# A change to a kernel

A Trainium2 kernel in raw Bass. Each change is traced through the code before it is run; then its result is given, and at the end why.

## The inputs

From the reference program:

~~~python
D_MODEL = 1024
BATCH = 1
SEQ = 512
DEPTH = 2
CHUNK = 64
HEAD_DIM = 64
ROT_DIM = HEAD_DIM // 4
ROPE_THETA = 500000.0
N_HEADS_A = 6
N_HEADS_B = 5
N_HEADS_C = 5
WIDTH_A = N_HEADS_A * HEAD_DIM
WIDTH_B = N_HEADS_B * HEAD_DIM
WIDTH_C = N_HEADS_C * HEAD_DIM
MIX_WIDTH = WIDTH_A + WIDTH_B + WIDTH_C
IDX_HEADS = 8
IDX_DIM = 64
TOPK_MAX = 256
PREV_CHUNKS = 8
BAND = (PREV_CHUNKS + 1) * CHUNK
REL_CLIP = 128
Q_BLOCK = 128
N_BRANCH = 3
FFN_HIDDEN = -(-8 * D_MODEL // (3 * 256)) * 256
RMS_EPS = 1e-6
FORGET_BIAS_LO = 2.0
FORGET_BIAS_HI = 6.0
SPLIT_SIZES = (WIDTH_A, WIDTH_A, WIDTH_A, IDX_HEADS * IDX_DIM, IDX_DIM, IDX_HEADS,
               3 * WIDTH_B, 3 * WIDTH_C, N_HEADS_C, N_BRANCH * D_MODEL)
IN_WIDTH = sum(SPLIT_SIZES)
CTX_LEN = 256
GRID_W = 64
POOL_WIDTH = 512
POOL_WINDOWS = (2, 4, 8, 16)
POOL_GROUPS = len(POOL_WINDOWS)
POOL_GC = POOL_WIDTH // POOL_GROUPS
N_HEADS = 4
V_DIM = 2 * HEAD_DIM
QK_WIDTH = N_HEADS * 2 * HEAD_DIM
ROPE_BASE = 10000.0
def setup_inputs(seed=0):
    out = dict(first_inputs(seed))
    for name, value in second_inputs(seed + 1).items():
        if name != "x":
            out[name + "_2"] = value
    return out
def setup_inputs(seed=0):
    import zlib
    import numpy as np
    out = dict(_drawn_inputs(seed))
    spreads = {}
    factors = {'ada_b': 3.679,
     'norm1_g': 4.099,
     'rel_bias': 3.373,
     'g_mix_2': 7.047,
     'g_mlp_2': 3.836,
     'lam_q2_2': 5.216,
     'g_subln_2': 8.0}
    for name, (base, spread) in spreads.items():
        noise = np.random.default_rng([zlib.crc32(name.encode()), seed]).standard_normal(out[name].shape)
        drawn = base * np.exp(spread * noise) if base else spread * noise
        out[name] = __import__('jax').numpy.asarray(drawn.astype(out[name].dtype))
    for name, factor in factors.items():
        out[name] = (out[name] * factor).astype(out[name].dtype)
    return out
~~~

## The kernel

This version passes the check below. Parts that the changes do not touch are left out, as marked.

~~~python
from contextlib import ExitStack, contextmanager
import numpy as np
import concourse.bass as bass
from concourse import mybir
from concourse.alu_op_type import AluOpType as ALU
F32 = mybir.dt.float32
F32R = mybir.dt.float32r
BF16 = mybir.dt.bfloat16
I32 = mybir.dt.int32
ACT = mybir.ActivationFunctionType
AX = mybir.AxisListType
P = 128
D = 1024
KT = D // P
T = 512
TT = T // P
TC = 256
TA = TC + T
HD = 64
CHUNK = 64
EPS = 1e-6
NEG = -1.0e30
TAKEN = -3.0e38
TOPK = min(256, T // 4)
HA, HB, HC, HI = 6, 5, 5, 8
WA, WB, WC = HA * HD, HB * HD, HC * HD
OQA, OKA, OVA = 0, WA, 2 * WA
OQI = 3 * WA
OKI = OQI + HI * HD
OWI = OKI + HD
OB = OWI + HI
OC = OB + 3 * WB
OF = OC + 3 * WC
OG = OF + HC
INW = OG + 3 * D
FFN = -(-8 * D // 768) * 256
TILES = ([OQA + P * i for i in range(6)] + [OQI + P * i for i in range(4)] + [OKI]
# ... lines 38 to 40 left out
REL = 128
NH2 = 4
POOLW = 512
WINDOWS = (2, 4, 8, 16)
INW2 = 2048
DFF = 4 * D
DEPTH = 2
PAD = 8
UPAD = TA + 4 * PAD
REL_ROW = 512
SLOT = 9 * 2 * P
CREDIT = 4096
class Progress:
    def __init__(self, nc, sem, engine=None, step=1):
        self.sem, self.step, self.steps = sem, step, 0
        self.count = CREDIT
        (engine or nc.sync).sem_inc(sem, self.count)
    def after(self, instruction):
        instruction.then_inc(self.sem, self.step)
        self.builder.waiting.pop(id(self.engine), None)
        self.count = self.count + self.step
        self.steps += self.step
        return (self, self.count, self.steps)
class Buffer:
    def __init__(self, writer):
        self.writer, self.last = writer, []
class Builder:
    def __init__(self, nc, plan):
        self.nc, self.plan, self.n_loops = nc, plan, 0
        self.ctx = ExitStack()
        self.marks = []
        self.counters, self.seen, self.waiting = [], {}, {}
        self.pe = self.counter("pe_done", nc.tensor)
        self.act = self.counter("act_done", nc.scalar)
        self.dve = self.counter("dve_done", nc.vector)
        self.pool = self.counter("pool_done", nc.gpsimd)
        self.held = self.ctx.enter_context(nc.semaphore("held"))
    def counter(self, name, engine=None, step=1):
        c = Progress(self.nc, self.ctx.enter_context(self.nc.semaphore(name)), engine, step)
        c.engine, c.builder = engine, self
        self.counters.append(c)
        return c
    def wait(self, engine, *tokens):
        for token in tokens:
            if token is None:
                continue
            if isinstance(token, list):
                self.wait(engine, *token)
                continue
            counter, count, steps = token
            key = (id(engine), id(counter))
            if steps is not None and key in self.seen and self.seen[key] >= steps:
                continue
            waiting = self.waiting.setdefault(id(engine), set())
            if not isinstance(count, int) and id(counter) in waiting:
                self.hold(engine)
                waiting.clear()
            engine.wait_ge(counter.sem, count)
            waiting.add(id(counter))
            if not isinstance(count, int) and engine not in (self.nc.tensor, self.nc.scalar):
                self.hold(engine)
                waiting.clear()
            if steps is not None:
                self.seen[key] = steps
    def mark(self, name):
        self.marks.append((name, self.nc.next_id()))
    def hold(self, engine):
        engine.sem_inc(self.held, 1)
    def acquire(self, buffer):
        self.wait(buffer.writer, *buffer.last)
# ... lines 111 to 129 left out
        before = [b.last for b in buffers]
# ... lines 131 to 134 left out
            for (c, count, _), d in zip(start, delta):
                if d:
                    c.count = count + i * d
            carried = []
            for b, end in zip(buffers, ends):
                if end is not None:
                    b.last = [(start[n][0], start[n][1] + i * delta[n] + (off - delta[n]), start[n][2] + off - delta[n])
                              for n, off in end] + earlier.get(id(b), [])
                else:
                    b.last = list(b.last)
                carried.append(b.last)
            yield i
            found = [c.steps - s for c, _, s in start]
            now = []
            for b, was in zip(buffers, carried):
                now.append(None if b.last is was else
                           [(at[id(c)], steps - start[at[id(c)]][2]) for c, _, steps in b.last])
            self.plan[key] = {"delta": found, "ends": now}
        for (c, count, steps), d in zip(start, found):
            c.count = count + trips * d
            c.steps = steps + trips * d
        for b, end, was in zip(buffers, now, before):
            b.last = was if end is None else [
                (start[n][0], start[n][1] + (trips - 1) * found[n] + off,
                 start[n][2] + (trips - 1) * found[n] + off) for n, off in end]
        self.seen = seen
def before_loop(tokens):
    return [(c, count, None) for c, count, _ in tokens]
def dyn(ap, index):
    if isinstance(index, int):
        return ap[:, index]
    got = ap[:, bass.ds(index, 1)]
    if len(got.shape) == 3:
        return got.rearrange("p a n -> p (a n)")
    return got
def program(nc, plan, a, n_first=2, n_second=2):
    b = Builder(nc, plan)
    tensor, vector, scalar, gpsimd, sync = nc.tensor, nc.vector, nc.scalar, nc.gpsimd, nc.sync
    pe, act, dve, pool = b.pe, b.act, b.dve, b.pool
    names = {}
    def sb(scope, name, shape, dt=F32):
        names[name] = names.get(name, 0) + 1
        if names[name] > 1:
            name = f"{name}_{names[name]}"
        return scope.enter_context(nc.sbuf_tensor(name, shape, dt))
    top = b.ctx
    X = sb(top, "x", [P, KT, TA])
    raw = sb(top, "raw_weights", [P, 2, SLOT])
    whi = sb(top, "weights_hi", [P, 2, SLOT], F32R)
    wlo = sb(top, "weights_lo", [P, 2, SLOT], F32R)
    cst = sb(top, "constants", [P, 6, P])
    ident, perm, meanm, dup, dupperm, sel = (cst[:, n, :] for n in range(6))
    identb = sb(top, "identity_bf16", [P, P], BF16)
    causal = sb(top, "causal_bf16", [P, P], BF16)
    eps = sb(top, "eps", [P, 1])
    cond = sb(top, "cond", [P, KT, 32])
    mod = sb(top, "mod", [P, 48, 3])
    ada_bias = sb(top, "ada_bias", [P, 48])
    ada_rows = sb(top, "ada_rows", [P, 2, 256])
    col = sb(top, "norm_columns", [P, 2, KT, 3])
    small = sb(top, "small", [P, 16, 4])
    psum = top.enter_context(nc.psum_tensor("psum", [P, 8 * 512], F32))
    bank = [psum[:, 512 * n:512 * n + 512] for n in range(8)]
    bank_use = [Buffer(tensor) for _ in range(8)]
    arrived = [b.counter(f"weights_arrived{r}", step=16) for r in range(2)]
    loaded = [b.counter(f"small_load{n}", step=16) for n in range(8)]
    loads = [0]
    raw_use = [Buffer(sync), Buffer(sync)]
    split_use = [Buffer(gpsimd), Buffer(gpsimd)]
    ring, split_ring = [0], [0]
    def load(dst, src):
        loads[0] += 1
        return loaded[loads[0] % 8].after(scalar.dma_start(dst, src))
    def fetch(kt, cols, pieces):
        r = ring[0] % 2
        ring[0] += 1
        view = raw[:, r, 0:kt * cols].rearrange("p (k n) -> p k n", k=kt)
        b.acquire(raw_use[r])
        for ks, cs, rows, src in pieces:
            token = arrived[r].after(sync.dma_start(view[0:rows, ks, cs], src))
        return r, view, token
    def weights(kt, cols, pieces):
        from_, _, token = fetch(kt, cols, pieces)
        n = kt * cols
        r = split_ring[0] % 2
        split_ring[0] += 1
        b.acquire(split_use[r])
        b.wait(gpsimd, token)
        hi_done = pool.after(gpsimd.tensor_scalar(whi[:, r, 0:n], raw[:, from_, 0:n], 1.0, 1.0, ALU.mult, ALU.mult))
        b.wait(gpsimd, hi_done)
        done = pool.after(gpsimd.tensor_tensor(wlo[:, r, 0:n], raw[:, from_, 0:n], whi[:, r, 0:n].bitcast(F32),
                                               ALU.subtract))
        raw_use[from_].last = [done]
        hi = whi[:, r, 0:n].rearrange("p (k n) -> p k n", k=kt)
        lo = wlo[:, r, 0:n].rearrange("p (k n) -> p k n", k=kt)
        return r, hi, lo, done
    def rows_of(w, l, r0, kt, c0, cols):
        if l is None:
            v = w[r0:r0 + kt * P] if isinstance(r0, int) else w[bass.ds(r0, kt * P)]
        else:
            v = w[bass.ds(l, 1)].rearrange("l r c -> (l r) c") if not isinstance(l, int) else w[l]
            v = v[r0:r0 + kt * P] if isinstance(r0, int) else v[bass.ds(r0, kt * P)]
        v = v.rearrange("(k p) c -> p k c", p=P)
        return v[:, :, c0:c0 + cols] if isinstance(c0, int) else v[:, :, bass.ds(c0, cols)]
    def matrix(w, l, c0, cols, kt=KT, r0=0):
        return weights(kt, cols, [(slice(0, kt), slice(0, cols), P, rows_of(w, l, r0, kt, c0, cols))])
    def product(out, stationary, moving, first, last):
        (sh, sl), (mh, ml) = stationary, moving
        tensor.matmul(out, sh, mh, start=first, stop=False)
        tensor.matmul(out, sh, ml, start=False, stop=False)
        return tensor.matmul(out, sl, mh, start=False, stop=last)
    small_use = {}
    for r in range(2):
        raw_use[r].last = [dve.after(vector.memset(raw[:, r, :], 0.0))]
    t_const = load(cst[:], a["consts"])
    t_x = load(X[:, :, TC:TA], a["x_t"].rearrange("(k p) t -> p k t", p=P))
    t_ctx = load(X[:, :, 0:TC], a["ctx_t"].rearrange("(k p) t -> p k t", p=P))
    with ExitStack() as s:
        cm = sb(s, "causal_f32", [P, P])
        t_cm = load(cm[:], a["causal"])
        b.wait(vector, t_cm, t_const)
        dve.after(vector.tensor_copy(identb[:], ident))
        dve.after(vector.tensor_copy(causal[:], cm[:]))
        dve.after(vector.memset(eps[:], EPS))
        t_init = dve.after(vector.memset(small[:], 0.0))
        for e in (tensor, scalar):
            b.wait(e, t_init, t_const)
    START = t_init
    def all_done(*engines):
        for e in engines:
            for c in (pe, act, dve):
                if c.steps:
                    b.wait(e, (c, c.count, c.steps))
    def condition(sources):
        with ExitStack() as s:
            cin = sb(s, "cond_in", [P, 3, KT])
            sg = sb(s, "cond_sigmoid", [P, 3, KT])
            all_done(scalar, vector)
            t = [load(cin[:, m, :], src) for m, src in enumerate(sources)]
            z = dve.after(vector.memset(cond[:], 0.0))
            m = len(sources)
            b.wait(scalar, t)
            t = act.after(scalar.activation(sg[:, 0:m, :], cin[:, 0:m, :], ACT.Sigmoid))
            b.wait(vector, t, z)
            for n in range(m):
                dve.after(vector.tensor_tensor(cond[:, :, n], cin[:, n, :], sg[:, n, :], ALU.mult))
            all_done(scalar, tensor)
    def ada_first():
        with ExitStack() as s:
            rows = sb(s, "ada_rows", [P, 2, 512])
            m = 3
            row_use = Buffer(scalar)
            row_use.last = [(dve, dve.count, dve.steps)]
            t_b = load(ada_bias[:], a["ada_b_cols"][0])
            b.wait(vector, t_b)
            with b.loop(2, [*raw_use, *bank_use[0:4], row_use]) as i:
                for half in range(2):
                    b.acquire(bank_use[half])
                    for q in range(2):
                        c0 = i * 1024 + (half * 2 + q) * 256
                        r, view, t = fetch(KT, 256, [(slice(0, KT), slice(0, 256), P,
                                                      rows_of(a["ada_w"], 0, 0, KT, c0, 256))])
                        b.wait(tensor, t)
                        for kk in range(2):
                            for g in range(4):
                                ins = tensor.matmul(bank[half][32 * g:32 * g + 32, 256 * q:256 * q + 256],
                                                    cond[:, 4 * kk + g, :], view[:, 4 * kk + g, :],
                                                    start=kk == 0, stop=kk == 1, tile_position=(0, 32 * g))
                        t_rows = pe.after(ins)
                        raw_use[r].last = [t_rows]
                    b.wait(scalar, t_rows)
                    if half == 0:
                        b.acquire(row_use)
                    t_copy = act.after(scalar.copy(rows[:, half, :], bank[half][:, :]))
                    bank_use[half].last = [t_copy]
                    b.acquire(bank_use[2 + half])
                    b.wait(tensor, t_copy)
                    for n in range(4):
                        ins = tensor.matmul(bank[2 + half][:, n * m:n * m + m], rows[:, half, n * P:n * P + P],
                                            sel[:, 0:m], start=n == 0, stop=n == 3, skip_group_check=True)
                    t_cols = pe.after(ins)
                    b.wait(vector, t_cols)
                    bc = ada_bias[:, bass.ds(i * 8 + half * 4, 4)]
                    for mm in range(m):
                        t_mod = dve.after(vector.tensor_tensor(
                            mod[:, bass.ds(i * 8 + half * 4, 4), mm],
                            bank[2 + half][:, 0:4 * m].rearrange("p (n m) -> p n m", m=m)[:, :, mm], bc, ALU.add))
                    bank_use[2 + half].last = [t_mod]
                    if half == 1:
                        row_use.last = [t_cols]
            all_done(vector, scalar, tensor)
    def ada_steps(slots, row_banks, col_bank):
        n = len(slots)
# ... lines 328 to 383 left out
        step.finish = finish
        return step
    def ada_slots(layer, j0, j1):
        return [(layer + j // 24, j % 24) for j in range(j0, j1)]
    def load_bias(layer, with_next):
        all_done(scalar)
        for l_, c0, c1 in ((layer, 16, 48), (layer + 1, 0, 16))[0:1 + with_next]:
            src = a["ada_b_cols"][l_] if isinstance(l_, int) else \
                a["ada_b_cols"][bass.ds(l_, 1)].rearrange("l p n -> (l p) n")
            b.wait(vector, load(ada_bias[:, c0:c1], src[:, c0:c1]))
    def norm_scales(g, sc, sh, m):
        b.wait(vector, (dve, dve.count, dve.steps))
        t = dve.after(vector.scalar_tensor_tensor(out=col[:, 0, :, m], in0=mod[:, sc * 8:sc * 8 + 8, m], scalar=1.0,
                                                  in1=g, op0=ALU.add, op1=ALU.mult))
        t = dve.after(vector.tensor_copy(col[:, 1, :, m], mod[:, sh * 8:sh * 8 + 8, m]))
        return t
    def squares(x0, x1, tmp, bk):
        n = x1 - x0
        b.acquire(bank_use[bk])
        for pair in range(KT // 2):
            first, second = (tmp["work"][:, 2 * (pair % 2) + i, 0:n] for i in range(2))
            b.acquire(tmp["sq_use"][pair % 2])
            act.after(scalar.activation(first, X[:, 2 * pair, x0:x1], ACT.Square))
            t = act.after(scalar.activation(second, X[:, 2 * pair + 1, x0:x1], ACT.Square))
            b.wait(vector, t)
            t = dve.after(vector.tensor_tensor(first, first, second, ALU.add))
            b.wait(tensor, t)
            t = pe.after(tensor.matmul(bank[bk][:, 0:n], meanm, first, start=pair == 0, stop=pair == KT // 2 - 1))
            tmp["sq_use"][pair % 2].last = [t]
        return t
    def inverse_root(t, x0, x1, tmp, bk):
        rstd = tmp["rstd"][:, 0:x1 - x0]
        b.wait(scalar, t)
        b.acquire(tmp["rstd_use"])
        t = act.after(scalar.activation(rstd, bank[bk][:, 0:x1 - x0], ACT.Sqrt, bias=eps[:, 0:1]))
        bank_use[bk].last = [t]
        b.wait(vector, t)
        t = dve.after(vector.reciprocal(rstd, rstd))
        b.wait(vector, t)
        return rstd
    def norm_buffers(s):
        return {"rstd": sb(s, "rstd", [P, 512]), "work": sb(s, "norm_work", [P, 4, 512]),
                "sq_use": [Buffer(scalar), Buffer(scalar)], "rstd_use": Buffer(scalar)}
    h_ready = {}
    def norm(segments, hh, hl, ada_parts):
        with ExitStack() as s:
            tmp = norm_buffers(s)
            scaled = tmp["work"]
            use = [Buffer(vector) for _ in range(4)]
            all_done(scalar, vector, tensor)
            for seg, (x0, x1, h0, m) in enumerate(segments):
                n = x1 - x0
# ... lines 436 to 439 left out
                step()
                rstd = inverse_root(t, x0, x1, tmp, 7 - seg)
                for u_ in use:
                    u_.last = [t]
                th = {}
                for k in range(KT + 1):
                    if k < KT:
                        u = scaled[:, k % 4, 0:n]
                        b.acquire(use[k % 4])
                        t = dve.after(vector.scalar_tensor_tensor(out=u, in0=X[:, k, x0:x1], scalar=col[:, 0, k, m:m + 1],
                                                                  in1=rstd, op0=ALU.mult, op1=ALU.mult))
                        tmp["rstd_use"].last = [t]
                        b.wait(scalar, t)
                        th[k] = act.after(scalar.activation(hh[:, k, h0:h0 + n], u, ACT.Identity, bias=col[:, 1, k, m:m + 1]))
                    step()
                    if k:
                        k -= 1
                        b.wait(vector, th[k])
                        t = dve.after(vector.scalar_tensor_tensor(
                            out=hl[:, k, h0:h0 + n], in0=scaled[:, k % 4, 0:n], scalar=col[:, 1, k, m:m + 1],
                            in1=hh[:, k, h0:h0 + n].bitcast(F32), op0=ALU.add, op1=ALU.subtract))
                        use[k % 4].last = [t]
# ... lines 462 to 464 left out
                step.finish()
            all_done(scalar, vector)
    def split_out(hi, lo, value, token):
        b.wait(scalar, token)
        t = act.after(scalar.copy(hi, value))
        b.wait(vector, t, token)
        return dve.after(vector.tensor_tensor(lo, value, hi.bitcast(F32), ALU.subtract))
# ... lines 472 to 487 left out
    def natural(slot, c, n, h, tok0, bk):
        r, hi, lo, ready = slot
        b.wait(tensor, ready)
        b.acquire(bank_use[bk])
        for k in range(KT):
            xh, xl = h(k)
            ins = product(bank[bk][:, 0:n], (xh[:, tok0:tok0 + P], xl[:, tok0:tok0 + P]),
                          (hi[:, k, c:c + n], lo[:, k, c:c + n]), k == 0, k == KT - 1)
        t = pe.after(ins)
        split_use[r].last = [t]
        return t
    ALLBUF = [*raw_use, *split_use, *bank_use]
# ... lines 500 to 507 left out
    def h1(k):
        return hh[:, k, :], hl[:, k, :]
    def rope_tables():
        with ExitStack() as s:
            pi_ = sb(s, "pos_int", [P, T], I32)
            ang = sb(s, "angle", [P, T])
            turns = sb(s, "turns", [P, T])
            ti = load(pi_[:], a["positions"].to_broadcast((P, T)))
            tc = load(small[:, 0, 0:2], a["rope_cols"])
            b.wait(vector, tc, ti)
            def step(ins):
                t = dve.after(ins)
                b.wait(vector, t)
                return t
            step(vector.tensor_copy(ang[:], pi_[:]))
            step(vector.tensor_scalar(ang[:], ang[:], small[:, 0, 0:1], None, ALU.mult))
            magic = 1.5 * 2.0 ** 23
            tau = 2.0 * np.pi
            parts = [6.28125]
            parts.append(float(np.float32(np.round((tau - parts[0]) * 2 ** 21) / 2 ** 21)))
            parts.append(float(tau - parts[0] - parts[1]))
            for quarter, red in ((0.25, ropec), (0.0, ropes)):
                step(vector.tensor_scalar(turns[:], ang[:], float(1.0 / tau), quarter, ALU.mult, ALU.add))
                step(vector.tensor_scalar(turns[:], turns[:], magic, None, ALU.add))
                step(vector.tensor_scalar(turns[:], turns[:], magic, None, ALU.subtract))
                src = ang
                for part in parts:
                    step(vector.scalar_tensor_tensor(out=red[:], in0=turns[:], scalar=-part, in1=src[:],
                                                     op0=ALU.mult, op1=ALU.add))
                    src = red
                if quarter:
                    step(vector.tensor_scalar(red[:], red[:], float(np.pi / 2), None, ALU.add))
                t = step(vector.tensor_scalar(red[:], red[:], 3.14159, -3.14159, ALU.min, ALU.max))
        return t
    def rope_sines(t):
        b.wait(scalar, t)
        for x in (ropec, ropes):
            t = act.after(scalar.activation(x[:], x[:], ACT.Sin))
        b.wait(vector, t)
        dve.after(vector.tensor_scalar(ropes[:], ropes[:], small[:, 0, 1:2], None, ALU.mult))
# ... lines 548 to 560 left out
    def first_layer(l):
        b.wait(scalar, t_x, t_ctx)
        b.wait(vector, t_x, t_ctx)
        wi = a["w_in"]
        all_done(scalar)
        t_cols = load(pcol[:], a["cols1"][bass.ds(l, 1)].rearrange("l p n -> (l p) n"))
        load_bias(l, True)
        bt = pcol[:, 2 * KT:2 * KT + len(TILES)]
# ... lines 569 to 572 left out
        norm_scales(pcol[:, 0:KT], 1, 0, 0)
        norm([(TC, TA, 0, 0)], hh, hl, [ada_slots(l, 8, 12)])
        mix = ExitStack()
        oh = sb(mix, "o_hi", [P, 9, T], F32R)
# ... lines 577 to 595 left out
        with ExitStack() as s:
            work, relu, tmp, ki = soft[:, 0:3, :], soft[:, 3:5, :], soft[:, 5, :], soft[:, 7, :]
            qi = [val[:].rearrange("p n c -> p (n c)")[:, T * n:T * n + T] for n in range(3)] + [frow[:, 0, :]]
            tmp_use = Buffer(vector)
            all_done(tensor, vector, scalar)
            t_q = []
            for half in range(2):
# ... lines 603 to 612 left out
            b.wait(scalar, t)
            t_k = act.after(scalar.activation(ki, bank[4][:, :], ACT.Identity, bias=bt[:, TKI:TKI + 1]))
            bank_use[4].last = [t_k]
            for n in range(4):
                t_q[n] = rope(t_q[n], qi[n], ropec[:], ropes[:], tmp, tmp_use, 5 + n % 2)
            b.wait(tensor, t_k)
            b.acquire(bank_use[7])
            for n in range(TT):
# ... lines 621 to 637 left out
            b.wait(vector, t1, t2)
            t_k = dve.after(vector.tensor_tensor(ki, ki, tmp, ALU.add))
            b.wait(tensor, t_k)
            b.wait(scalar, t_k)
            b.mark("idxscore")
            relu_use = [Buffer(scalar), Buffer(scalar)]
# ... lines 644 to 686 left out
        def select():
            for i in range(3):
                b.acquire(chain[i])
                dve.after(vector.tensor_scalar(maska[:, i + 1, 0:(i + 2) * P], work[:, i, 0:(i + 2) * P],
                                               -2.9e38, NEG, ALU.is_gt, ALU.mult))
            t = dve.after(vector.memset(maska[:, 0, 0:P], 0.0))
            b.wait(vector, t)
            t = dve.after(vector.memset(maska[0:CHUNK, 0, CHUNK:P], NEG))
            b.wait(vector, t)
# ... lines 696 to 761 left out
        def attend(n_heads, tile0, kind, t_qk, t_v):
            units = [(h, i) for h in range(n_heads) for i in range(TT)]
            st = {}
            def load_diagonals(h):
                b.acquire(relt_use)
                src = a["rel"]
                st["d", h] = load(relt[:], bass.AP(src.tensor, l * (HB * REL_ROW) + h * REL_ROW, [[1, P], [1, 384]]))
            def prepare(h):
                if kind == "B":
# ... lines 771 to 841 left out
            def exponential(u):
# ... lines 843 to 845 left out
                nm, rs = stat[:, u % 4, 0:1], stat[:, u % 4, 1:2]
                src, scale = (bank[bk][:, 0:w], 1.0) if kind == "A" else (logit[:, q, 0:w], -1.0)
                b.wait(scalar, st["m", u])
                b.acquire(prob_use[q])
                t = act.after(scalar.activation(prob[:, q, 0:w], src, ACT.Exp, bias=nm, scale=scale, accum_out=rs))
                if kind == "A":
                    bank_use[bk].last = [t]
# ... lines 853 to 872 left out
            def take_out(u):
                h, i = units[u]
                w = (i + 1) * P
                q = u % 2
                bk = 2 + q
                b.wait(scalar, st["p", u])
                b.acquire(probt_use[q])
                t = act.after(scalar.copy(probt[:, q, 0:w], bank[bk][:, 0:w]))
                bank_use[bk].last = [t]
                st["t", u] = t
# ... lines 883 to 940 left out
        def forget_columns():
            b.wait(tensor, *f_sum)
            b.acquire(bank_use[7])
            for n in range(TT):
                ins = tensor.matmul(bank[7][:, n * HC:n * HC + HC], F[:, n * P:n * P + P], ident[0:HC, 0:HC],
                                    start=n == 0, stop=n == TT - 1, skip_group_check=True)
            t = pe.after(ins)
            b.wait(vector, t)
            t = dve.after(vector.tensor_copy(fcol[:].rearrange("p n h -> p (n h)"), bank[7][:, 0:TT * HC]))
            bank_use[7].last = [t]
            b.wait(scalar, t)
# ... lines 952 to 964 left out
        attend(HC, 6, "C", *tokens)
        all_done(tensor, vector, scalar)
        att.close()
        b.mark("mix1")
        ys = ExitStack()
        yh = sb(ys, "y_hi", [P, KT, T], F32R)
        yl = sb(ys, "y_lo", [P, KT, T], F32R)
        all_done(tensor, vector, scalar)
        with ExitStack() as s:
            gate = sb(s, "gates", [P, 6, T])
# ... lines 975 to 979 left out
            with b.loop(KT // 2, [*ALLBUF, *gate_use]) as jj:
# ... lines 981 to 999 left out
                for q in range(2):
# ... lines 1001 to 1023 left out
                    for n in (q, 2 + q, 4 + q):
                        gate_use[n].last = [t]
            all_done(tensor, vector, scalar)
        b.mark("out1")
        residual(a["w_out"], l, lambda k: (yh[:, k, :], yl[:, k, :]), KT, 0, [(TC, TA, 0, 2, 0)])
        ys.close()
        mix.close()
        b.mark("norm1b")
        norm_scales(pcol[:, KT:2 * KT], 4, 3, 0)
        norm([(TC, TA, 0, 0)], hh, hl, [ada_slots(l, 28, 32)])
        with ExitStack() as s:
            uh = sb(s, "hidden_hi", [P, 8, T], F32R)
            ul = sb(s, "hidden_lo", [P, 8, T], F32R)
            b.mark("ffn1")
            sg = sb(s, "silu", [P, 2, T])
            sg_use = [Buffer(scalar), Buffer(scalar)]
            hid = [Buffer(tensor), Buffer(tensor)]
            wf = a["w_ffn_in"]
            all_done(vector, scalar)
            h_ready.update({k: before_loop([t]) for k, t in h_ready.items()})
            for t0, nt in ((0, 8), (8, 8), (16, 6)):
                b.wait(scalar, (pe, pe.count, pe.steps))
                b.wait(vector, (pe, pe.count, pe.steps))
                with b.loop(nt // 2, [*ALLBUF, *sg_use, *hid]) as i:
                    for q in range(2):
                        c0 = (i * 2 + (t0 + q)) * P
                        slot = weights(KT, 256, [(slice(0, KT), slice(0, P), P, rows_of(wf, l, 0, KT, c0, P)),
                                                 (slice(0, KT), slice(P, 2 * P), P, rows_of(wf, l, 0, KT, c0 + FFN, P))])
                        bg_, bu_ = 2 * q, 2 * q + 1
                        tg = transposed(slot, 0, h1, [(0, T)], [bg_])
                        tu = transposed(slot, P, h1, [(0, T)], [bu_])
                        b.wait(scalar, tg)
                        b.acquire(sg_use[q])
                        t = act.after(scalar.activation(sg[:, q, :], bank[bg_][:, :], ACT.Sigmoid))
                        b.wait(vector, t, tg)
                        t = dve.after(vector.tensor_tensor(sg[:, q, :], bank[bg_][:, :], sg[:, q, :], ALU.mult))
                        bank_use[bg_].last = [t]
                        b.wait(vector, t, tu)
                        t = dve.after(vector.tensor_tensor(sg[:, q, :], bank[bu_][:, :], sg[:, q, :], ALU.mult))
                        bank_use[bu_].last = [t]
                        t = split_out(dyn(uh, i * 2 + q), dyn(ul, i * 2 + q), sg[:, q, :], t)
                        sg_use[q].last = hid[q].last = [t]
                residual(a["w_ffn_out"], l, lambda k: (uh[:, k, :], ul[:, k, :]), nt, t0 * P, [(TC, TA, 0, 5, 0)],
                         [h_.last for h_ in hid])
            all_done(tensor, vector, scalar)
    def residual(w, l, h, kt, r0, segments, ready=None):
        if ready is None:
            b.wait(tensor, (dve, dve.count, dve.steps), (act, act.count, act.steps))
        n_seg = len(segments)
        with b.loop(2, ALLBUF) as i:
            if ready is not None:
                h_ready.update({kt - len(ready) + n: before_loop(t) for n, t in enumerate(ready)})
            for q in range(2):
                slot = matrix(w, l, i * 512 + q * 256, 256, kt=kt, r0=r0)
                for c in range(2):
                    tile = i * 4 + 2 * q + c
                    banks = [(2 * q + c) * n_seg + n for n in range(n_seg)]
                    t = transposed(slot, c * P, h, [(h0, h0 + x1 - x0) for x0, x1, _, _, h0 in segments], banks)
                    b.wait(vector, t)
                    for bk, (x0, x1, m, part, _) in zip(banks, segments):
                        xs = dynx(tile, x0, x1)
                        g = mod[:, bass.ds(part * 8 + tile, 1), m]
                        t = dve.after(vector.scalar_tensor_tensor(out=xs, in0=bank[bk][:, 0:x1 - x0], scalar=g, in1=xs,
                                                                  op0=ALU.mult, op1=ALU.add))
                        bank_use[bk].last = [t]
    def dynx(tile, x0, x1):
        return X[:, bass.ds(tile, 1), x0:x1].rearrange("p a n -> p (a n)")
    def scale_norm(g):
        with ExitStack() as s:
            tmp = norm_buffers(s)
            gf = sb(s, "norm_g", [P, KT])
            all_done(vector, scalar, tensor)
            t_g = load(gf[:], g)
            rstd = inverse_root(squares(TC, TA, tmp, 7), TC, TA, tmp, 7)
            b.wait(vector, t_g)
            for k in range(KT):
                dve.after(vector.scalar_tensor_tensor(out=X[:, k, TC:TA], in0=X[:, k, TC:TA], scalar=gf[:, k:k + 1],
                                                      in1=rstd, op0=ALU.mult, op1=ALU.mult))
            all_done(vector, scalar, tensor)
    negsel = sb(first, "minus_row_select", [P, HC, P])
    t_ns = load(negsel[0:HC], a["negsel"])
    b.wait(tensor, t_ns)
    condition([a["c_cols"], a["c2_cols"], a["cctx_cols"]])
    b.mark("ada")
    t_angles = rope_tables()
    ada_first()
    rope_sines(t_angles)
    if n_first:
        with b.loop(n_first, ALLBUF) as l:
            first_layer(l)
    first.close()
    scale_norm(a["final1_cols"])
    second = ExitStack()
    gh = sb(second, "h2_hi", [P, KT, TA], F32R)
    gl = sb(second, "h2_lo", [P, KT, TA], F32R)
    cos2 = sb(second, "axial_cos", [P, T])
    sin2 = sb(second, "axial_sin", [P, T])
    perm2 = sb(second, "swap_halves", [P, P])
    edge = sb(second, "edge_factors", [P, 4, 16])
    pcol2 = sb(second, "layer_columns_2", [P, 2 * KT + 4 + 1])
    lamr = sb(second, "lambda_rows", [P, 4, HD])
    lams = sb(second, "lambda_columns", [P, 8])
    stat2 = sb(second, "softmax_stats_2", [P, 4, 8])
    def h2(k):
        return gh[:, k, :], gl[:, k, :]
    CTX, TOK = (0, TC), (TC, TA)
    def second_layer(L, last):
        lam0 = 0.8 - 0.6 * float(np.exp(-0.3 * L))
        all_done(vector, scalar, tensor)
        t_c = load(pcol2[:], a["cols2"][L])
        t_l = load(lamr[:], a["lam"][L:L + 1].to_broadcast((P, 4, HD)))
        b.wait(vector, t_c, t_l)
        b.wait(scalar, t_c, t_l)
        load_bias(DEPTH + L, not last)
        for n in range(2):
            t = dve.after(vector.tensor_tensor(lamr[:, 2 * n, :], lamr[:, 2 * n, :], lamr[:, 2 * n + 1, :], ALU.mult))
            b.wait(vector, t)
            t = dve.after(vector.tensor_reduce(lams[:, n:n + 1], lamr[:, 2 * n, :], AX.X, ALU.add))
        b.wait(scalar, t)
        t = act.after(scalar.activation(lams[:, 2:4], lams[:, 0:2], ACT.Exp))
        b.wait(vector, t)
        t = dve.after(vector.tensor_tensor(lams[:, 4:5], lams[:, 2:3], lams[:, 3:4], ALU.subtract))
        b.wait(vector, t)
        dve.after(vector.tensor_scalar(lams[:, 5:6], lams[:, 4:5], lam0, -1.0, ALU.add, ALU.mult))
        dve.after(vector.tensor_scalar(lams[:, 6:7], pcol2[:, 2 * KT + 4:2 * KT + 5], 1.0 - lam0, None, ALU.mult))
        b.mark("norm2")
        for m in (1, 2):
            norm_scales(pcol2[:, 0:KT], 1, 0, m)
        norm([(0, TC, 0, 2), (TC, TA, TC, 1)], gh, gl, [ada_slots(DEPTH + L, 8, 14), ada_slots(DEPTH + L, 14, 20)])
        att = ExitStack()
        b.mark("proj2")
        q_t = sb(att, "q2", [P, NH2, TA])
        k_t = sb(att, "k2", [P, NH2, TA])
        v_n = sb(att, "v2", [P, TA // P, NH2 * P])
        u_t = sb(att, "pool_in", [P, NH2, UPAD])
        prob = sb(att, "maps", [P, 2, 2 * TA])
        probt = sb(att, "map_t", [P, 2, TA])
        tmp = prob[:, 0, 0:T]
        tmp_use = Buffer(vector)
        w = a["w_in_2"]
        all_done(vector, scalar, tensor)
        t_z = dve.after(vector.memset(u_t[:], 0.0))
        b.wait(scalar, t_z)
        segs = [TOK] if last else [CTX, TOK]
        for part, dst in ((0, u_t), (1, q_t), (2, k_t)):
            chunks = [CTX, TOK] if part == 2 else segs
            for half in range(2):
                slot = matrix(w, L, 512 * part + 256 * half, 256)
                for c in range(2):
                    n = 2 * half + c
                    banks = [2 * (n % 2) + i for i in range(len(chunks))]
                    t = transposed(slot, c * P, h2, chunks, banks)
                    b.wait(scalar, t)
                    for bk, (c0, c1) in zip(banks, chunks):
                        if part == 0:
                            o = PAD if c0 == 0 else 3 * PAD
                            t = act.after(scalar.copy(dst[:, n, o + c0:o + c1], bank[bk][:, 0:c1 - c0]))
                        else:
                            t = act.after(scalar.activation(dst[:, n, c0:c1], bank[bk][:, 0:c1 - c0], ACT.Copy,
                                                            scale=HD ** -0.5 if part == 1 else 1.0))
                        bank_use[bk].last = [t]
                    if part:
                        b.wait(vector, t)
                        rope(t, dst[:, n, TC:TA], cos2[:], sin2[:], tmp, tmp_use, 4 + n % 2, perm2[:])
        s_a, s_b = prob[:, 0, 0:UPAD], prob[:, 1, 0:UPAD]
        wp = ada_rows[:].rearrange("p a n -> p (a n)").rearrange("p (g d) -> p g d", g=4)
# ... lines 1190 to 1213 left out
        def pool_out(g, c0, c1):
            o = PAD if c0 == 0 else 3 * PAD
            b.acquire(bank_use[6])
            y = bank[6][:, 0:c1 - c0]
            t = pe.after(tensor.matmul(y, wp[:, g, :], u_t[:, g, o + c0:o + c1], start=True, stop=True))
            b.wait(scalar, t)
            scale = pcol2[:, 2 * KT + g:2 * KT + g + 1]
            t = act.after(scalar.activation(gh[:, g, c0:c1], y, ACT.Copy, scale=scale))
            b.wait(vector, t)
            t = dve.after(vector.scalar_tensor_tensor(out=gl[:, g, c0:c1], in0=y, scalar=scale,
                                                      in1=gh[:, g, c0:c1].bitcast(F32), op0=ALU.mult, op1=ALU.subtract))
            bank_use[6].last = mix_t[g] = [t]
        for half in range(2):
# ... lines 1227 to 1232 left out
            for g in (2 * half, 2 * half + 1):
                centred_mean(g)
        all_done(vector, scalar, tensor)
        t_w = load(wp, a["w_pool_2"][L].rearrange("g c d -> c g d"))
        b.mark("att2")
        head_rms = u_t[:, 2:4, :].rearrange("p a n -> p (a n)")[:, 0:TA]
# ... lines 1239 to 1242 left out
        for n in range(NH2):
            if not last:
                units += [(n, t, TC, 0) for t in range(2)]
            units += [(n, t, TA, 1) for t in range(2, TA // P)]
        st, ended, head_use = {}, [], Buffer(scalar)
# ... lines 1248 to 1265 left out
        def maximum(u):
            n, t, nk, _ = units[u]
            o = (u % 2) * 3 * 512
            b.wait(vector, st["s", u])
            st["m", u] = dve.after(vector.tensor_reduce(
                stat2[:, u % 4, 0:2], psum[:, o:o + 2 * max(nk, 512)].rearrange("p (m k) -> p m k", m=2)[:, :, 0:nk],
                AX.X, ALU.max, negate=True))
        def exponential(u):
            n, t, nk, _ = units[u]
            q = u % 2
            o = q * 3 * 512
            nm, rs = stat2[:, u % 4, 0:2], stat2[:, u % 4, 2:4]
            b.wait(scalar, st["m", u])
            b.acquire(prob_use[q])
            for m in range(2):
                tk = act.after(scalar.activation(prob[:, q, m * nk:m * nk + nk], psum[:, o + m * max(nk, 512):o + m * max(nk, 512) + nk],
                                                 ACT.Exp, bias=nm[:, m:m + 1], accum_out=rs[:, m:m + 1]))
            pair_use[q].last = [tk]
            st["e", u] = tk
        def combine(u):
            n, t, nk, _ = units[u]
            q = u % 2
            rs, rr = stat2[:, u % 4, 2:4], stat2[:, u % 4, 4:6]
            e0, e1 = prob[:, q, 0:nk], prob[:, q, nk:2 * nk]
            b.wait(vector, st["e", u])
            tk = dve.after(vector.reciprocal(rr, rs))
            b.wait(vector, tk)
            tk = dve.after(vector.tensor_scalar(e1, e1, rr[:, 1:2], lams[:, 5:6], ALU.mult, ALU.mult))
            b.wait(vector, tk)
            st["c", u] = dve.after(vector.scalar_tensor_tensor(out=e0, in0=e0, scalar=rr[:, 0:1], in1=e1,
                                                               op0=ALU.mult, op1=ALU.add))
# ... lines 1297 to 1309 left out
        def take_out(u, j0):
            n, t, nk, _ = units[u]
            q = u % 2
            j1 = min(j0 + 4, nk // P)
            if j0 >= j1:
                return
            b.wait(scalar, st["p", u])
            if j0 == 0:
                b.acquire(probt_use[q])
            tk = act.after(scalar.copy(probt[:, q, j0 * P:j1 * P], bank[6][:, 0:(j1 - j0) * P]))
            bank_use[6].last = [tk]
            st["t", u] = tk
        def values(u):
# ... lines 1323 to 1333 left out
            if t == TA // P - 1 or (not is_tok and t == 1):
                c0, c1 = (TC, TA) if is_tok else (0, TC)
                b.wait(scalar, tk)
                t_o = act.after(scalar.copy(q_t[:, n, c0:c1], bank[7][:, 0:c1 - c0]))
# ... lines 1338 to 1340 left out
        def head_norm(n, t_o):
            x0 = TC if last else 0
            ho, rms = q_t[:, n, x0:TA], head_rms[:, x0:TA]
            b.wait(scalar, t_o)
# ... lines 1345 to 1369 left out
        def head_step():
            if ended and next(ended[0], "done") == "done":
                ended.pop(0)
# ... lines 1373 to 1390 left out
                b.wait(tensor, t_w)
                for c0, c1 in segs:
                    pool_out(g, c0, c1)
        while ended:
            head_step()
        all_done(vector, scalar)
        att.close()
        out_segs = [(TC, TA, 1, 2, TC)] if last else [(TC, TA, 1, 2, TC), (0, TC, 2, 2, 0)]
        b.mark("out2")
        residual(a["w_out_2"], L, h2, KT, 0, out_segs, [mix_t[k] for k in range(KT)])
        b.mark("norm2b")
        for m in (1, 2):
            norm_scales(pcol2[:, KT:2 * KT], 4, 3, m)
        if last:
            norm([(TC, TA, TC, 1)], gh, gl, [ada_slots(DEPTH + L, 20, 24)])
        else:
            norm([(0, TC, 0, 2), (TC, TA, TC, 1)], gh, gl,
                 [ada_slots(DEPTH + L, 20, 26), ada_slots(DEPTH + L, 26, 32)])
        with ExitStack() as s:
            uh = sb(s, "hidden2_hi", [P, 8, TA], F32R)
            ul = sb(s, "hidden2_lo", [P, 8, TA], F32R)
            b.mark("mlp2")
            sq = sb(s, "relu_squared", [P, 4, T])
            sq_use = [Buffer(scalar), Buffer(scalar)]
            hid_use = Buffer(scalar)
            hid = [Buffer(tensor) for _ in range(4)]
            all_done(vector, scalar)
            h_ready.update({k: before_loop([t]) for k, t in h_ready.items()})
            with b.loop(DFF // D, [*ALLBUF, *sq_use, *hid, hid_use]) as chunk:
                b.acquire(hid_use)
                with b.loop(2, [*ALLBUF, *sq_use, *hid]) as i:
                    for q in range(2):
                        slot = matrix(a["w_mlp1_2"], L, chunk * D + i * 512 + q * 256, 256)
                        for c in range(2):
                            banks = [(2 * q + c) * len(segs) + n for n in range(len(segs))]
                            t = transposed(slot, c * P, h2, segs, banks)
                            for bk, (c0, c1) in zip(banks, segs):
                                sb_ = bk % 2
                                y = sq[:, sb_, 0:c1 - c0]
                                square = sq[:, 2 + sb_, 0:c1 - c0]
                                dst = i * 4 + (2 * q + c)
                                hi, lo = (g_[:, bass.ds(dst, 1), c0:c1].rearrange("p a n -> p (a n)") for g_ in (uh, ul))
                                b.wait(scalar, t)
                                b.acquire(sq_use[sb_])
                                tk = act.after(scalar.activation(y, bank[bk][:, 0:c1 - c0], ACT.Relu))
                                bank_use[bk].last = [tk]
                                b.wait(vector, tk)
                                b.wait(scalar, tk)
                                t_s = dve.after(vector.tensor_tensor(square, y, y, ALU.mult))
                                tk = act.after(scalar.activation(hi, y, ACT.Square))
                                b.wait(vector, tk, t_s)
                                tk = dve.after(vector.tensor_tensor(lo, square, hi.bitcast(F32), ALU.subtract))
                                sq_use[sb_].last = [tk]
                            hid[2 * q + c].last = [tk]
                out_segs = [(x0, x1, m, 5, h0) for x0, x1, m, _, h0 in out_segs]
                residual(a["w_mlp2_2"], L, lambda k: (uh[:, k, :], ul[:, k, :]), KT, chunk * D, out_segs,
                         [h_.last for h_ in hid])
                hid_use.last = [(pe, pe.count, pe.steps)]
            all_done(vector, scalar, tensor)
    load_t = [load(cos2[:], a["cos2"]), load(sin2[:], a["sin2"]), load(perm2[:], a["perm2"]), load(edge[:], a["edge"])]
    b.wait(vector, *load_t)
    b.wait(tensor, *load_t)
    for L in range(n_second):
        second_layer(L, L == DEPTH - 1)
    second.close()
    scale_norm(a["g_final_cols"])
    out = a["out"].rearrange("(k p) t -> k p t", p=P)
    stores = b.counter("stores", step=16)
    all_done(sync)
    for k in range(KT):
        t_out = stores.after(sync.dma_start(out[k], X[:, k, TC:TA]))
    b.wait(sync, t_out)
    return b
def columns(v):
    v = np.asarray(v)
    v = v.reshape(v.shape[:-1] + (v.shape[-1] // P, P))
    return np.ascontiguousarray(np.swapaxes(v, -1, -2))
def swap_matrix(half, span):
    m = np.zeros((P, P), np.float32)
    for r in range(P):
        d = r % HD
        if d < span:
            m[r, r + half if d % (2 * half) < half else r - half] = 1.0
    return m
def constants():
    ident = np.eye(P, dtype=np.float32)
    swap = swap_matrix(8, 16)
    dup = np.zeros((P, P), np.float32)
    dup[np.arange(P) % HD, np.arange(P)] = 1.0
    sel = np.zeros((P, P), np.float32)
    for g in range(4):
        sel[32 * g, 0] = sel[32 * g + 1, 1] = sel[32 * g + 2, 2] = 1.0
    consts = np.stack([ident, swap, np.full((P, P), 1.0 / D, np.float32), dup, dup @ swap, sel], 1)
    d = np.arange(P) % HD
    inv = np.where(d < 16, 500000.0 ** (-(d % 8) / 8.0), 0.0)
    sign = np.where(d < 8, -1.0, np.where(d < 16, 1.0, 0.0))
    negsel = np.zeros((HC, HC, P), np.float32)
    for h in range(HC):
        negsel[h, h] = -1.0
    causal = np.where(np.arange(P)[None, :] <= np.arange(P)[:, None], 0.0, NEG)
    t = np.arange(T)
    j = np.arange(HD // 4)
    freq = 10000.0 ** (-j / (HD // 4.0))
    angle = np.concatenate([(t // 64)[:, None] * freq, (t % 64)[:, None] * freq], -1).T
    angle = angle[np.arange(P) % (HD // 2)]
    half = np.where(np.arange(P) % HD < HD // 2, -1.0, 1.0)[:, None]
    edge = np.ones((P, 4, 16), np.float32)
    for g, w in enumerate(WINDOWS):
        for e in range(8):
            edge[:, g, e] = w / min(w, e + w // 2)
            edge[:, g, 8 + e] = w / min(w, (8 - e) + w // 2)
    second = {"cos2": np.cos(angle).astype(np.float32), "sin2": (np.sin(angle) * half).astype(np.float32),
              "perm2": swap_matrix(HD // 2, HD), "edge": edge}
    return {**second, "consts": np.ascontiguousarray(consts), "rope_cols": np.stack([inv, sign], 1).astype(np.float32),
            "negsel": negsel, "causal": causal.astype(np.float32)}
def lay_out(i):
    i = {k: np.asarray(v) for k, v in i.items()}
    b_in = i["b_in"]
    tiles = np.stack([b_in[:, o:o + P] for o in TILES], -1)
    gates = columns(b_in[:, OG:])
    rel = i["rel_bias"]
    rel = np.concatenate([rel, np.repeat(rel[:, :, -1:], REL_ROW - rel.shape[2], 2)], 2)
    a = {
        "x_t": np.ascontiguousarray(i["x"][0].T), "ctx_t": np.ascontiguousarray(i["ctx_2"][0].T),
        "positions": i["positions"], "c_cols": columns(i["c"][0]),
        "ada_w": np.concatenate([i["ada_w"], i["w_ada_2"]]), "ada_b_cols": columns(np.concatenate([i["ada_b"], i["b_ada_2"]])),
        "cols1": np.concatenate([columns(i["norm1_g"]), columns(i["norm2_g"]), tiles, gates], -1),
        "w_in": i["w_in"], "b_in": b_in, "rel": rel, "w_branch": i["w_branch"], "w_out": i["w_out"],
        "final1_cols": columns(i["final_g"]), "w_ffn_in": i["w_ffn_in"], "w_ffn_out": i["w_ffn_out"], "g_final_cols": columns(i["g_final_2"]),
    }
    a.update({
        "c2_cols": columns(i["c_2"][0]), "cctx_cols": columns(i["c_ctx_2"]),
        "cols2": np.concatenate([columns(i["g_mix_2"]), columns(i["g_mlp_2"]), columns(i["s_pool_2"]),
                                 columns(i["g_subln_2"])], -1),
        "lam": np.stack([i["lam_q1_2"], i["lam_k1_2"], i["lam_q2_2"], i["lam_k2_2"]], 1),
        "w_in_2": i["w_in_2"], "w_pool_2": i["w_pool_2"], "w_out_2": i["w_out_2"],
# ... lines 1527 to 1530 left out
def kernel(**inputs):
# ... lines 1532 to 1534 left out
    def build(plan):
        nc = bacc.Bacc("TRN2", target_bir_lowering=False, num_devices=1)
        a = {n: nc.dram_tensor(f"in_{n}", v.shape, mybir.dt.from_np(v.dtype), kind="ExternalInput").ap()
             for n, v in arrays.items()}
        a["out"] = nc.dram_tensor("out_t", (D, T), F32, kind="ExternalOutput").ap()
        with program(nc, plan, a).ctx:
            pass
        return nc
# ... lines 1543 to 1548 left out
~~~

## The check

Each version is built for the chip and then run in the instruction-level simulator with its race detector on. The run must end, and the outputs must be finite and agree with the reference within bounds. A version can fail by a data race, a semaphore race, a deadlock, NaN or inf, wrong values, a read of memory that it has not written, or a refusal by the build. The simulator fills memory that was never written with NaN and refuses most reads of bytes that still belong to an earlier tile.

## Change 1, to the kernel above

~~~diff
--- before.py
+++ after.py
@@ -197,14 +197,14 @@
     bank = [psum[:, 512 * n:512 * n + 512] for n in range(8)]
     bank_use = [Buffer(tensor) for _ in range(8)]
     arrived = [b.counter(f"weights_arrived{r}", step=16) for r in range(2)]
-    loaded = [b.counter(f"small_load{n}", step=16) for n in range(8)]
+    loaded = [b.counter(f"small_load{n}", step=16) for n in range(12)]
     loads = [0]
     raw_use = [Buffer(sync), Buffer(sync)]
     split_use = [Buffer(gpsimd), Buffer(gpsimd)]
     ring, split_ring = [0], [0]
     def load(dst, src):
         loads[0] += 1
-        return loaded[loads[0] % 8].after(scalar.dma_start(dst, src))
+        return loaded[loads[0] % 12].after(scalar.dma_start(dst, src))
     def fetch(kt, cols, pieces):
         r = ring[0] % 2
         ring[0] += 1
@@ -247,8 +247,6 @@
     for r in range(2):
         raw_use[r].last = [dve.after(vector.memset(raw[:, r, :], 0.0))]
     t_const = load(cst[:], a["consts"])
-    t_x = load(X[:, :, TC:TA], a["x_t"].rearrange("(k p) t -> p k t", p=P))
-    t_ctx = load(X[:, :, 0:TC], a["ctx_t"].rearrange("(k p) t -> p k t", p=P))
     with ExitStack() as s:
         cm = sb(s, "causal_f32", [P, P])
         t_cm = load(cm[:], a["causal"])
@@ -1096,16 +1094,18 @@
             t_g = load(gf[:], g)
             rstd = inverse_root(squares(TC, TA, tmp, 7), TC, TA, tmp, 7)
             b.wait(vector, t_g)
-            for k in range(KT):
-                dve.after(vector.scalar_tensor_tensor(out=X[:, k, TC:TA], in0=X[:, k, TC:TA], scalar=gf[:, k:k + 1],
-                                                      in1=rstd, op0=ALU.mult, op1=ALU.mult))
+            t_k = [dve.after(vector.scalar_tensor_tensor(out=X[:, k, TC:TA], in0=X[:, k, TC:TA], scalar=gf[:, k:k + 1],
+                                                         in1=rstd, op0=ALU.mult, op1=ALU.mult)) for k in range(KT)]
             all_done(vector, scalar, tensor)
+        return t_k
     negsel = sb(first, "minus_row_select", [P, HC, P])
     t_ns = load(negsel[0:HC], a["negsel"])
     b.wait(tensor, t_ns)
     condition([a["c_cols"], a["c2_cols"], a["cctx_cols"]])
     b.mark("ada")
     t_angles = rope_tables()
+    t_x = load(X[:, :, TC:TA], a["x_t"].rearrange("(k p) t -> p k t", p=P))
+    t_ctx = load(X[:, :, 0:TC], a["ctx_t"].rearrange("(k p) t -> p k t", p=P))
     ada_first()
     rope_sines(t_angles)
     if n_first:
@@ -1453,11 +1453,11 @@
     for L in range(n_second):
         second_layer(L, L == DEPTH - 1)
     second.close()
-    scale_norm(a["g_final_cols"])
+    scaled = scale_norm(a["g_final_cols"])
     out = a["out"].rearrange("(k p) t -> k p t", p=P)
     stores = b.counter("stores", step=16)
-    all_done(sync)
     for k in range(KT):
+        b.wait(sync, scaled[k])
         t_out = stores.after(sync.dma_start(out[k], X[:, k, TC:TA]))
     b.wait(sync, t_out)
     return b
~~~

### Trace

1. The diff, hunk by hunk.
 - Hunk 1: `loaded` grows from 8 to 12 counters (semaphores `small_load0` to `small_load11`), and `load` picks one with `loads[0] % 12`.
 - Hunks 2 and 4: the two loads that fill `X` (`t_x` for columns TC:TA, `t_ctx` for 0:TC) move from just after `t_const` to between `rope_tables()` and `ada_first()`, still on the scalar queue.
 - Hunk 3: `scale_norm` collects the eight DVE tokens of its final multiplies in `t_k` and returns that list after the `with`.
 - Hunk 5: `all_done(sync)` is replaced by `b.wait(sync, scaled[k])` before each of the eight stores.

2. Semaphore count. The printed counters are pe, act, dve, pool, held, two `weights_arrived`, twelve `small_load` and one `stores`, or 20. The Trainium skill gives 256 per NeuronCore. Each new counter gets its own `sem_inc(sem, 4096)` from sync, since `engine` is None. A wait for 4096+16 needs the credit and all 16 of the DMA, so neither part alone meets it. Both list size and modulus are 12, so the index runs 0 to 11 and stays in range.

3. Which semaphore does each load take? By the printed calls: const 1, cm 2, negsel 3, the three `condition` loads 4, 5, 6, `ti` 7, `tc` 8, `t_x` 9, `t_ctx` 10, `t_b` 11. Then `pcol` in the loop body is load 12 on counter 0, and the two `load_bias` loads are 13 and 14 on counters 1 and 2. Any load in an unseen line shifts these numbers without changing the distance rule: a counter recurs only after 12 issues in straight code.

4. Can two loads in flight share a counter, so that one's partial increments meet the other's wait? The Trainium skill warns of exactly that for two DMAs on one semaphore. Load 13 shares counter 1 with `t_const`, which scalar itself waited on. Load 14 shares counter 2 with `t_cm`, which vector waited on before the copies whose `t_init` scalar waits for. From `t_x` at 9 to its wait at the head of `first_layer`, the printed loads are only `t_ctx` and `t_b`, on 10 and 11. No collision there.

5. The back edge needs its own look, because the Python index is fixed per body. The printed body has `pcol`, two bias loads and five `load_diagonals(h)`, at least eight; further loads may be in lines left out. With 8 to 12 loads a counter serves once per trip. With 13, the last load of trip 0 and the first of trip 1 would share one. Does something separate them? The body's first load follows `all_done(scalar)`, which waits for the pe, act and dve totals, hence for compute that consumed the earlier trip's loads; `load_bias` does `all_done(scalar)` again. The first and last trips (two in all, `n_first=2`) are therefore separated at that point. The wait of `relt` is in lines left out and is not altered.

6. The waits `b.wait(scalar, t_x, t_ctx)` and `b.wait(vector, t_x, t_ctx)` stand inside the loop with integer counts 4112. In trip 0 they block until the full 16 have come. In trip 1 the value is already at least 4112, whether or not the body also uses counters 9 and 10. Since the semaphores only rise in the printed code, this cannot block. The internals of `loop` are left out, but the tokens remain ordinary ones made before it.

7. Who reads `X` before the moved load lands? Between old and new position the printed code runs the constants, `condition`, `rope_tables` and `negsel`. They touch `cond`, `cin`, `sg`, `small`, `ropec`, `ropes`. `ada_first` then uses `ada_bias`, `raw`, `rows`, `sel` and `mod`; `rope_sines` uses `ropec` and `ropes`. None names `X`. The first printed readers are `squares` (scalar Square) and the multiplies in `norm` on vector, both behind the waits of step 6. `residual` writes `X` on vector, also behind them. The two loads cover 0:TC and TC:TA, so every column of `X` has a writer.

8. Does the new DMA position overwrite anything live? `X` belongs to `top`, allocated once, so no scope that closed in `rope_tables` shares its bytes. The names `t_x` and `t_ctx` are closure variables of `program`, assigned before the first call of `first_layer`, so the late binding resolves.

9. `scale_norm` next. The comprehension keeps `for k in range(KT)` in order, with the same eight operands. Each `dve.after` adds one, so if the DVE count is N before it, the tokens are N+1 to N+8. `gf`, `rstd` and `vector` are visible in the nested scope. `all_done` stays inside the `with`, and `return t_k` is reached with the name bound. The call for `final1_cols` drops the result harmlessly.

10. Do the stores still wait for their data? Store 0 waits for DVE N+1, store 4 for N+5, store 7 for N+8. The increment sits on the multiply that writes `X[:, k, TC:TA]`; the skill's PSUM page says that engine-attached updates fire on completion, and that the VectorE queue is strict FIFO. Thus a count of N+1+k means multiply k has finished, and multiplies still running write other k slices. Is a wait skipped by `self.seen`? Only if sync had already seen as many steps; N+1 is newer than any earlier sync wait, and each later one is larger by one.

11. What did the removed `all_done(sync)` also cover? It waited for pe and act. Those engines only read `X` in `squares` and `norm`; a store also only reads. The earlier DVE writes to `X` precede multiply k on the same counter. Nothing writes `X` after it. The final `b.wait(sync, t_out)` asks for 4096 + 8·16 = 4224, which needs every store's full 16, so the common `stores` semaphore cannot release early.

12. Could the new sync waits close a cycle? The multiplies wait for `t_g`, issued by scalar, and for rstd; neither depends on a store. Sync's earlier fetches come before these waits in program order. The credits of `stores` are issued before the first store wait.

13. Weighing: the riskiest new access is the DMA of `X[:, k, TC:TA]` while the DVE is still multiplying later slices; `b.wait(sync, scaled[k])` orders it. The late load of `X` is closed by the two waits at the head of `first_layer`. The remaining doubt lies in how many loads the unseen body lines make. No fault follows from the printed lines, so a pass is forecast.

Verdict before the run: it passes the check (chance of passing: 93 in 100).

### Result

The version passed the check.

## Why change 1 passed

A near version failed with a semaphore race:

~~~text
SemaphoreRace: Activation (I-138) increments semaphore 110:small_load3 from 4112 to 4128 and is not ordered after PE (I-96)'s wait for it >= 4112, which can be met by Activation (I-77) (incremented it to 4112) and also by this update: on hardware the wait may pass after either.
~~~

From that version to this one:

~~~diff
--- before.py
+++ after.py
@@ -198,5 +198,5 @@
     bank_use = [Buffer(tensor) for _ in range(8)]
     arrived = [b.counter(f"weights_arrived{r}", step=16) for r in range(2)]
-    loaded = [b.counter(f"small_load{n}", step=16) for n in range(8)]
+    loaded = [b.counter(f"small_load{n}", step=16) for n in range(12)]
     loads = [0]
     raw_use = [Buffer(sync), Buffer(sync)]
@@ -205,5 +205,5 @@
     def load(dst, src):
         loads[0] += 1
-        return loaded[loads[0] % 8].after(scalar.dma_start(dst, src))
+        return loaded[loads[0] % 12].after(scalar.dma_start(dst, src))
     def fetch(kt, cols, pieces):
         r = ring[0] % 2
~~~

In the near version `load` used `loads[0] % 8`. By the printed calls negsel is load 3 and `t_b` in `ada_first` is load 11. Since 11 % 8 = 3, both increment `small_load3`.

The message shows 4112 from I-77, then 4128 from I-138, with PE I-96 waiting for >= 4112. Likely these are the negsel load, the `t_b` load and `b.wait(tensor, t_ns)`. The message names engines and ids, not these calls.

Scalar never learned that PE had passed its wait. `condition` calls `all_done(scalar, tensor)`, but `if c.steps:` skips pe, which has no step before the matmuls of `ada_first`.

Moving `t_x` and `t_ctx` behind negsel made it load 3. With those two loads at their old place, negsel was load 5, sharing with load 13, issued after `all_done(scalar)` had waited for pe.

With `range(12)` and `% 12`, `t_b` takes counter 11, which no earlier load uses. Counter 3 returns at load 15, inside the body behind `all_done(scalar)`, which now includes pe.

The rule comes from the message: an increment that could also meet a wait must be ordered after that wait or after the increments that the wait counted. The Trainium skill's warning about two in-flight DMAs on one semaphore points the same way; the chip effect is not run.

The trace in hindsight. The forecast was right, but the decisive risk was not closed in its own terms. Step 3 gave negsel 3 and `t_b` 11, which decide the case.

Step 1: "Hunk 5" is false; the diff has four hunks, and the moved loads and `scale_norm` share the third. Step 11: "Those engines only read `X`" is false for PE, whose matmul in `squares` reads `meanm` and `first`.

Step 4 asked about loads in flight and named only the scalar and vector waits; it passed over the PE wait for `t_ns`. Step 5 counts five `load_diagonals(h)` in the printed body, but only its definition is printed, none of its calls. Steps 5 and 6 rest partly on left-out body lines and `loop`. The pass settles, for the simulator, the doubt about their load count and the per-slice store waits.

To carry over. When moving loads that take semaphores round-robin, renumber every load and, for each reuse whose increment could also meet a wait on the earlier value, check that the issuing engine is ordered after that wait, or after the increments which that wait counted, including the wait of an engine that has only waited so far.
